# A change to a kernel

A Trainium2 kernel in raw Bass. Each change is traced through the code before it is run; then its result is given, and at the end why.

## The inputs

From the reference program:

~~~python
D_MODEL = 1024
BATCH = 1
SEQ = 1024
DEPTH = 1
DEC_BATCH = 8
DEC_SEQ = 16
PAST_LEN = 512
CHUNK = 64
RMS_EPS = 1e-6
L2_EPS = 1e-6
A_HEADS = 8
A_HEAD_DIM = 64
A_WIDTH = A_HEADS * A_HEAD_DIM
A_PREV_CHUNKS = 8
A_REACH = A_PREV_CHUNKS * CHUNK
A_BAND = A_REACH + CHUNK
MAX_REL = 128
B_HEADS = 4
B_DK = 128
B_DV = 128
B_KW = B_HEADS * B_DK
B_VW = B_HEADS * B_DV
B_CONV_CH = 2 * B_KW + B_VW
CONV_WIDTH = 4
D_FF = 4 * D_MODEL
IN_SPLIT_SIZES = (A_WIDTH, A_WIDTH, A_WIDTH, B_CONV_CH, B_VW, B_HEADS, B_HEADS, D_MODEL, D_MODEL)
IN_COLS = sum(IN_SPLIT_SIZES)
kernel_name = "hybrid_chunkband_attn_gated_deltanet_step"
_drawn_inputs = setup_inputs
def setup_inputs(seed: int = 0) -> dict:
    key = jax.random.key(seed)
    ks = jax.random.split(key, 24)
    f32 = jnp.float32
    cache_len = min(A_REACH, PAST_LEN)
    def nrm(k, shape, scale):
        return jax.random.normal(k, shape, f32) * scale
    def gain(k, shape):
        return 1.0 + 0.02 * jax.random.normal(k, shape, f32)
    return {
        'x_prompt': nrm(ks[0], (BATCH, SEQ, D_MODEL), 1.0),
        'x_sample': nrm(ks[1], (DEC_BATCH, DEC_SEQ, D_MODEL), 1.0),
        'cache_attn_k': nrm(ks[2], (DEPTH, DEC_BATCH, cache_len, A_HEADS, A_HEAD_DIM), 1.0),
        'cache_attn_v': nrm(ks[3], (DEPTH, DEC_BATCH, cache_len, A_HEADS, A_HEAD_DIM), 1.0),
        'state_conv': nrm(ks[4], (DEPTH, DEC_BATCH, CONV_WIDTH - 1, B_CONV_CH), 1.0),
        'state_delta': nrm(ks[5], (DEPTH, DEC_BATCH, B_HEADS, B_DK, B_DV), B_DK ** -0.5),
        'norm_mix_pre': gain(ks[6], (DEPTH, D_MODEL)),
        'w_in': nrm(ks[7], (DEPTH, D_MODEL, IN_COLS), D_MODEL ** -0.5),
        'rel_bias': nrm(ks[8], (DEPTH, A_HEADS, 2 * MAX_REL + 1), 0.2),
        'conv_w': nrm(ks[9], (DEPTH, CONV_WIDTH, B_CONV_CH), CONV_WIDTH ** -0.5),
        'a_log': jnp.log(jax.random.uniform(ks[10], (DEPTH, B_HEADS), f32, 1.0, 16.0)),
        'dt_bias': nrm(ks[11], (DEPTH, B_HEADS), 0.1),
        'delta_norm_w': gain(ks[12], (DEPTH, B_DV)),
        'w_proj_a': nrm(ks[13], (DEPTH, A_WIDTH, D_MODEL), A_WIDTH ** -0.5),
        'w_proj_b': nrm(ks[14], (DEPTH, B_VW, D_MODEL), B_VW ** -0.5),
        'w_out': nrm(ks[15], (DEPTH, D_MODEL, D_MODEL), D_MODEL ** -0.5),
        'norm_mix_post': gain(ks[16], (DEPTH, D_MODEL)),
        'norm_mlp_pre': gain(ks[17], (DEPTH, D_MODEL)),
        'w_up': nrm(ks[18], (DEPTH, D_MODEL, D_FF), D_MODEL ** -0.5),
        'w_down': nrm(ks[19], (DEPTH, D_FF, D_MODEL), D_FF ** -0.5),
        'norm_mlp_post': gain(ks[20], (DEPTH, D_MODEL)),
    }
def setup_inputs(seed=0):
    import zlib
    import numpy as np
    out = dict(_drawn_inputs(seed))
    spreads = {}
    factors = {'dt_bias': 3.915,
     'delta_norm_w': 37.28,
     'norm_mix_post': 10.265,
     'norm_mlp_pre': 37.399,
     'norm_mlp_post': 64.425,
     'rel_bias': 6.114,
     'cache_attn_k': 3.377}
    for name, (base, spread) in spreads.items():
        noise = np.random.default_rng([zlib.crc32(name.encode()), seed]).standard_normal(out[name].shape)
        drawn = base * np.exp(spread * noise) if base else spread * noise
        out[name] = __import__('jax').numpy.asarray(drawn.astype(out[name].dtype))
    for name, factor in factors.items():
        out[name] = (out[name] * factor).astype(out[name].dtype)
    return out
~~~

## The kernel

This version passes the check below. Parts that the changes do not touch are left out, as marked.

~~~python
import math
from contextlib import ExitStack
import concourse.bass as bass
from concourse import mybir
ALU = mybir.AluOpType
ACT = mybir.ActivationFunctionType
AX = mybir.AxisListType
F32 = mybir.dt.float32
F32R = mybir.dt.float32r
P = 128
D = 1024
DC = D // P
TP = 1024
NB, TS = 8, 16
T = TP + NB * TS
NT = T // P
NPT = TP // P
TG, NTG = 384, T // 384
AH, AD = 8, 64
AW = AH * AD
REACH = 512
NR = 128
HB, DK = 4, 128
CW = 4
CONV = 3 * HB * DK
# ... lines 26 to 33 left out
LEVELS = (1, 2, 4, 8, 16, 32)
WRING = 2
# ... lines 36 to 43 left out
def sems(env, tag, *names):
    made = [env.nc.alloc_semaphore(name=f"{tag}_{n}") for n in names]
    env.sems += made
    return made
def clear_sems(env):
    env.nc.clear_and_free_semaphores(env.sems)
    env.nc.all_engine_barrier()
    env.sems = []
def weight_pipe(env, tag, memory):
    w = Env()
    w.raw, w.hi, w.lo = memory
    w.landed = sems(env, tag, *[f"w_landed{i}" for i in range(WRING)])
    w.hi_made, w.lo_made, w.prod = sems(env, tag, "w_hi_made", "w_lo_made", "prod")
    return w
def slab_memory(env, tag, c):
    return [[c.enter_context(env.nc.sbuf_tensor(f"{tag}_{kind}{i}", [P, DC, P], dt)) for i in range(WRING)]
            for kind, dt in (("w_raw", F32), ("w_hi", F32R), ("w_lo", F32R))]
def load_slab(sp, w, i, s, src):
    sp.wait_ge(w.lo_made, 2 * i + s + 1)
    sp.dma_start(w.raw[s][:, :, :], src).then_inc(w.landed[s], 16)
def split_hi(act, w, i, s, last=None):
    act.wait_ge(w.landed[s], 16 * i + 16)
    act.wait_ge(*(last or (w.prod, NTG * (2 * i + s + 1))))
    act.activation(w.hi[s][:, :, :], w.raw[s][:, :, :], ACT.Copy).then_inc(w.hi_made, 1)
# ... lines 68 to 82 left out
def stage_norm_in(env):
    nc, I = env.nc, env.inp
    squared, rooted, inv, scaled, turned, gained, hi_made, lo_made, const, st_turned, st_copied, vec, gain_in = sems(
        env, "n", "squared", "rooted", "inv", "scaled", "turned", "gained", "hi_made", "lo_made",
        "const", "st_turned", "st_copied", "vec", "gain_in")
    xl = sems(env, "n", *[f"x_landed{t}" for t in range(NT)])
    RING = 4
    with ExitStack() as c:
# ... lines 91 to 96 left out
        st = c.enter_context(nc.sbuf_tensor("n_state", [NB * (CW - 1), CONV], F32))
        ps = [c.enter_context(nc.psum_tensor(f"n_ps{i}", [P, 4, P], F32)) for i in range(RING)]
# ... lines 99 to 108 left out
        def split(act, g):
            act.wait_ge(gained, g + 1)
            act.activation(out_of(env.x_hi, g), h[:, g % RING, :, :], ACT.Copy).then_inc(hi_made, 1)
        def gain(dve, g):
            dve.wait_ge(turned, g + 1)
# ... lines 114 to 124 left out
        def _(sp):
# ... lines 126 to 135 left out
            sp.dma_start(st[:, :], I["state_conv"].rearrange("l b w c -> (l b w) c")).then_inc(vec, 16)
# ... lines 137 to 223 left out
        def _(pe):
            pe.wait_ge(const, 3)
            for g in range(2 * NT):
# ... lines 227 to 233 left out
                last.then_inc(turned, 1)
# ... lines 235 to 239 left out
def stage_in_proj(env):
    nc, I = env.nc, env.inp
    with ExitStack() as c:
        w = env.w_in_pipe
        free, out_s0, out_s1, ab_made, conv_in, conv_y, conv_c, silued, ab_hi, ab_lo, tail, halo = sems(
            env, "i", "free", "sent0", "sent1", "ab_made", "conv_in", "conv_y", "conv_c", "silued",
            "ab_hi", "ab_lo", "tail", "halo")
        ab_rows, ab_read, gated, gact = sems(env, "i", "ab_rows", "ab_rows_read", "gates_dve", "gates_act")
# ... lines 248 to 252 left out
        at = env.arena
# ... lines 254 to 258 left out
        st = [staged(f"i_out{i}", [P, T]) for i in range(2)]
# ... lines 260 to 262 left out
        ps = [c.enter_context(nc.psum_tensor(f"i_ps{i}", [P, 512], F32)) for i in range(6)]
        ab_row = staged("i_ab_row", [2 * HB, T])
        at_, sp_m, sp_e = (staged(f"i_{name}", [P, 2 * NT, 2]) for name in ("at", "sp_m", "sp_e"))
        pab = c.enter_context(nc.psum_tensor("i_pab", [P, 2 * NT, 2 * HB], F32))
# ... lines 267 to 273 left out
        def _(sp):
# ... lines 275 to 279 left out
            for dst, row, sem in ((env.v, 2 * AW, env.v_in), (env.q, 0, env.qk_in), (env.k, AW, env.qk_in)):
# ... lines 281 to 295 left out
        def store(act, i, s):
            act.dma_start(env.proj[bass.ds((2 * i + s) * P, P), :], st[s][:, :]).then_inc(sent[s], 16)
        @block.scalar
        def _(act):
            act.wait_ge(ab_land, 16)
            act.activation(wab_hi[:, :, :], wab[:, :, :], ACT.Copy).then_inc(ab_hi, 1)
# ... lines 302 to 319 left out
            with act.Fori(NA // 2, NZ // 2) as i:
                for s in range(2):
# ... lines 322 to 325 left out
                    act.activation(st[s][:, :], y[s][:, :], ACT.Silu).then_inc(silued, 1)
# ... lines 327 to 337 left out
        def _(dve):
# ... lines 339 to 345 left out
            for g in range(NTG):
                dve.tensor_copy(ab_row[:, g * TG:(g + 1) * TG], ps[g][0:2 * HB, 0:TG]).then_inc(ab_read, 1)
            dve.wait_ge(ab_made, 1)
            for x in range(2):
                part = slice(64 * x, 64 * x + 64)
                src = pab[part, :, :].rearrange("i n (k q x) -> i x n k q", k=2, x=2)
                dve.tensor_copy(env.ab[part, :, :, :], src[:, x, :, :, :]).then_inc(tail, 1)
# ... lines 353 to 367 left out
            def plain(a, b):
                with dve.Fori(a, b) as i:
                    for s in range(2):
                        dve.wait_ge(sent[s], 16 * i + 16)
                        for g in range(NTG):
                            m = 3 * (2 * i + s) + g
                            dve.wait_ge(prod, m + 1 + CREDIT)
                            dve.tensor_copy(st[s][:, g * TG:(g + 1) * TG],
                                            ps[3 * s + g][:, 0:TG]).then_inc(free, 1)
            plain(0, NA // 2)
            dve.wait_ge(halo, 2)
            with dve.Fori(NA // 2, NZ // 2) as i:
                for s in range(2):
# ... lines 381 to 386 left out
                    for g in range(NTG):
                        m = 3 * (2 * i + s) + g
                        dve.wait_ge(prod, m + 1 + CREDIT)
                        if g < NTG - 1:
                            dve.tensor_copy(rp[s][:, hist + g * TG:hist + (g + 1) * TG],
                                            ps[3 * s + g][:, 0:TG]).then_inc(free, 1)
                        else:
                            rest = TP - g * TG
                            dve.tensor_copy(rp[s][:, hist + g * TG:hist + TP],
                                            ps[3 * s + g][:, 0:rest]).then_inc(conv_in, 1)
# ... lines 397 to 401 left out
                    dve.tensor_copy(env.conv_tail[:, bass.ds(cc, 1), 0:hist],
                                    rp[s][:, TP:TP + hist].unsqueeze(1)).then_inc(tail, 1)
                    dve.tensor_copy(env.conv_tail[:, bass.ds(cc, 1), hist:].rearrange("p a (b w) -> p (a b) w", w=hist),
                                    rs[s][:, :, TS:TS + hist]).then_inc(tail, 1)
# ... lines 406 to 426 left out
        def _(pe):
            pe.sem_inc(prod, CREDIT)
            pe.wait_ge(ab_lo, 1)
            for g in range(NTG):
                k = 0
                for cc in range(DC):
                    for a, b in ((wab_hi, env.x_lo), (wab_lo, env.x_hi), (wab_hi, env.x_hi)):
                        last = pe.matmul(ps[g][0:2 * HB, 0:TG], a[:, cc, :], b[:, cc, g * TG:(g + 1) * TG],
# ... lines 435 to 438 left out
            for n in range(2 * NT):
                first = TP + 64 * n if n < 2 else 64 * (n - 2)
                for x in range(2):
                    last = pe.matmul(pab[64 * x:64 * x + 64, n, :], ab_row[:, first:first + 64],
                                     env.ident[0:2 * HB, 0:2 * HB], start=True, stop=True)
            last.then_inc(ab_made, 1)
            with pe.Fori(0, HALF) as i:
                for s in range(2):
                    pe.wait_ge(w.lo_made, 2 * i + s + 1 + WRING)
                    for g in range(NTG):
                        m = 3 * (2 * i + s) + g
                        pe.wait_ge(free, m + 1)
                        last = slab_products(pe, w, s, env.x_hi, env.x_lo, ps[3 * s + g][:, 0:TG],
                                             range(DC), slice(g * TG, (g + 1) * TG))
                        last.then_inc(prod, 1)
def stage_attention(env):
    nc, I, O_ = env.nc, env.inp, env.out
    SC = AD ** -0.5
    KEYS = 5 * P
    STEP = AH + 1
    NU = NPT * STEP
    SR = 5
    HIST = CW - 1
    ROWS = (NB + 1) * HIST
    k_l0, v_l0, k_l1, v_l1 = sems(env, "a", "k_cache_landed0", "v_cache_landed0", "k_cache_landed1",
                                  "v_cache_landed1")
    k_landed, v_landed = (k_l0, k_l1), (v_l0, v_l1)
    rb_in, ext_out, hank_in, sb_in, picked = sems(env, "a", "rb_in", "ext_out", "hank_in", "sb_in", "picked")
    far_made, = sems(env, "a", "far_made")
    ext_made, pre_made, pre_a, pre_d, bias_made, saved = sems(
# ... lines 469 to 476 stand in the diff
        q, k, v = env.q, env.k, env.v
        vt = sb("v_tok", [P, NT, AW])
        k_out = nc.alloc_sbuf_tensor_at("a_k_out", [P, NT - NPT // 2, AW], F32, offset=env.ob_at)
        tail_out = nc.alloc_sbuf_tensor_at("a_tail_out", [ROWS, CONV], F32,
                                           offset=env.ob_at + 4 * (NT - NPT // 2) * AW)
        bias = sb("bias", [P, AH, KEYS])
        FAR = KEYS - 2 * P
        bias_s = sb("bias_s", [P, REACH + TS])
        bias_own = sb("bias_own", [P, 2 * P - TS])
        rb = sb("rb", [AH, 2 * NR + 1])
        spare = env.ob_at + 4 * (NT - NPT // 2) * AW + 4 * CONV
        ext = nc.alloc_sbuf_tensor_at("a_ext", [AH, 3 * P], F32, offset=spare)
        so = nc.alloc_sbuf_tensor_at("a_stream_out", [P, P], F32, offset=spare + 12 * P)
        assert spare + 16 * P <= env.tail_at
        kc = [sb(f"k_cache{i}", [P, 4, AW]) for i in range(2)]
        vc = [sb(f"v_cache{i}", [P, 4, AW]) for i in range(2)]
        kt = [sb(f"k_cache_t{i}", [P, 4, REACH]) for i in range(2)]
        hank = kt[0][:, :, :].rearrange("p a b -> p (a b)").rearrange("p (h m) -> p h m", m=2 * P)
        qd = [sb(f"q_diag{i}", [P, 4, 2 * TS]) for i in range(2)]
        late = env.c_at + 4 * CC * 256
        s = [sb(f"s{i}", [P, KEYS]) if i < 3 else nc.alloc_sbuf_tensor_at(
            f"a_s{i}", [P, KEYS], F32, offset=late + 4 * KEYS * (i - 3)) for i in range(SR)]
# ... lines 499 to 515 stand in the diff
            return b * STEP + AH
        def keys_of(u):
# ... lines 518 to 536 stand in the diff
            sp.wait_ge(ext_made, 2)
            sp.dma_start(scratch, ext[:, :]).then_inc(ext_out, 16)
            sp.wait_ge(ext_out, 16)
# ... lines 540 to 551 stand in the diff
                load_k(b)
                load_v(b)
            sp.wait_ge(pre_d, (NPRE) // 2)
            sp.wait_ge(pre_a, (NPRE + 1) // 2)
            for a, ts in ((0, TP), (P, 0)):
                sp.dma_start(env.c0[:, :, a:a + P], env.proj[3 * AW:3 * AW + CONV, ts:ts + P].rearrange(
                    "(c p) t -> p c t", p=P)).then_inc(env.c_in, 16)
            for h in range(AH):
                sp.dma_start(bias_s[h * TS:(h + 1) * TS, FAR:], bias[0:TS, h, FAR:FAR + P + TS]).then_inc(sb_in, 16)
            half = NPT // 2
            for name, src in (("k", k_out[:, 0:half, :]), ("v", vt[:, half:NPT, :])):
                sp.dma_start(O_[f"prompt_{name}"].rearrange("l a (t p) h d -> p (l a t) (h d)", p=P),
                             src).then_inc(saved, 16)
            for name, src in (("k", k_out[:, half, :]), ("v", vt[:, NPT, :])):
                sp.dma_start(O_[f"sample_{name}"].rearrange("l b t h d -> (l b t) (h d)"),
                             src).then_inc(saved, 16)
            sp.dma_start(O_["prompt_conv"].rearrange("l a w c -> (l a w) c"),
                         tail_out[0:HIST, :]).then_inc(saved, 16)
            sp.dma_start(O_["sample_conv"].rearrange("l b w c -> (l b w) c"),
                         tail_out[HIST:ROWS, :]).then_inc(saved, 16)
            for b in range(2, NB):
                load_k(b)
                load_v(b)
            sp.wait_ge(saved, 16 * 6)
            sp.wait_ge(env.c_in, 32)
        @block.gpsimd
        def _(pool):
# ... lines 579 to 584 left out
            for x in range(2):
                part = slice(64 * x, 64 * x + 64)
                step(pool.tensor_copy(env.cumc[part, :, :], env.cum[part, :, part]))
                step(pool.tensor_copy(env.levc[part, :, :], env.level[part, :, part]))
                step(pool.tensor_copy(env.identc[part, :], env.ident[part, part]))
                step(pool.tensor_copy(env.sel[:, x, :].rearrange("p (k q) -> p k q", q=2),
                                      env.ident[:, :].rearrange("p (q x r) -> p x r q", q=2, x=2)[:, x, 0:2, :]))
# ... lines 592 to 598 left out
            pool.wait_ge(sb_in, 16 * AH)
            pool.tensor_copy(bias_s[:, 0:FAR], bc(bias_s[:, FAR], 1, FAR)).then_inc(far_made, 1)
        def pre_read(eng, n, copy, sem):
            kind, t = PRE[n]
            eng.wait_ge(pre_made, n + 1)
            bank = banks[n % 4]
            if kind == "v":
                dst, src = vt[:, t, :], bank
            elif kind == "k":
                dst, src = k_out[:, t - NPT // 2, :], bank
            elif kind == "tail":
                dst, src = tail_out[:, t * 512:(t + 1) * 512], bank[0:ROWS, :]
            else:
                dst, src = bias[:, 2 * t:2 * t + 2, FAR:], bank.rearrange("p (h m) -> p h m", h=2)
            copy(dst, src).then_inc(sem, 1)
        @block.scalar
# ... lines 615 to 643 stand in the diff
                    if st >= SR:
                        act.wait_ge(r_made, st - SR + 1)
                    x = s[st % SR][:, 0:n]
                    act.activation(x, x, ACT.Exp, scale=-1.0, bias=nmax[:, st % SR:st % SR + 1],
                                   accum_out=rsum[:, st % SR:st % SR + 1]).then_inc(p_made, 1)
        @block.vector
        def _(dve):
            dve.wait_ge(rb_in, 16)
            dve.tensor_scalar(ext[:, 0:2 * P], rb[:, 1:2 * NR + 1], 1.0 / SC, None, ALU.mult).then_inc(ext_made, 1)
            dve.tensor_scalar(ext[:, 2 * P:3 * P], rb[:, 2 * NR:2 * NR + 1].to_broadcast([AH, P]), 1.0 / SC, None, ALU.mult
                              ).then_inc(ext_made, 1)
            for i in range(2):
                dve.memset(qd[i][:, :, :], 0.0).then_inc(qd_made, 1)
            dve.memset(bias_own[:, :], NEG).then_inc(bias_made, 1)
            for n in range(1, NPRE, 2):
                pre_read(dve, n, dve.tensor_copy, pre_d)
            dve.wait_ge(pre_a, (NPRE + 1) // 2)
            dve.wait_ge(pre_d, NPRE // 2)
            dve.memset(bias[0:64, :, KEYS - 64:], NEG).then_inc(bias_made, 1)
            dve.wait_ge(bias_made, 2)
# ... lines 664 to 673 stand in the diff
                    b, h, n, _ = keys_of(u)
                    W = n * P
                    if n > 2:
                        dve.wait_ge(far_made, 1)
                    dve.tensor_tensor_reduce(x[:, 0:W], ps[:, 0:W], bias[:, h, KEYS - W:], -SC, -NEG, ALU.add, ALU.min,
                                             least).then_inc(s_read, 1)
                else:
                    b = u // STEP
                    if b == 0:
                        dve.wait_ge(sb_in, 16 * AH)
                        dve.tensor_copy(bias_own[:, P - TS:P], bias_s[:, REACH:]).then_inc(bias_made, 1)
                        dve.wait_ge(far_made, 2)
                    dve.tensor_tensor_reduce(x[:, 0:REACH], ps[:, 0:REACH], bias_s[:, 0:REACH], -SC, -NEG, ALU.add, ALU.min,
                                             part[:, 0:1]).then_inc(s_part, 1)
                    dve.wait_ge(s_part, b + 1)
                    if b == 0:
                        dve.wait_ge(bias_made, 3)
                    dve.tensor_tensor_reduce(x[:, REACH:KEYS], ps[:, REACH:KEYS], bias_own[:, P - TS - TS * b:2 * P - TS - TS * b], -SC, part[:, 0:1],
                                             ALU.add, ALU.min, least).then_inc(s_read, 1)
            def recip(u):
                r = u % SR
                dve.wait_ge(p_made, u + 1)
                if u >= SR:
                    dve.wait_ge(p_scaled, u - SR + 1)
                dve.reciprocal(rinv[:, r:r + 1], rsum[:, r:r + 1]).then_inc(r_made, 1)
                dve.wait_ge(r_made, u + 1)
# ... lines 700 to 715 stand in the diff
                if st + 1 < NU and not prompt(st + 1):
                    b = (st + 1) // STEP
                    if n_qd == 2:
                        dve.wait_ge(qd_made, 2)
                    if b >= 2:
                        dve.wait_ge(s_made, stream(b - 2) + 1)
                    for half in range(2):
                        dve.tensor_copy(qd[b % 2][64 * half:64 * half + 64, :, TS * half:TS * half + TS],
                                        q[64 * half:64 * half + 64, :, TP + TS * b:TP + TS * (b + 1)]
                                        ).then_inc(qd_made, 1)
                    n_qd += 2
# ... lines 727 to 734 stand in the diff
                if n >= 4:
                    pe.wait_ge(pre_a if n % 2 == 0 else pre_d, (n - 4) // 2 + 1)
                bank = banks[n % 4]
                if kind == "bias" and t == 0:
                    pe.wait_ge(hank_in, 16)
                for i in range(4):
                    o = bank[:, i * P:(i + 1) * P]
                    if kind == "v":
                        last = pe.transpose(o, v[:, i, t * P:(t + 1) * P], env.ident[:, :])
                    elif kind == "k":
                        last = pe.transpose(o, k[:, i, t * P:(t + 1) * P], env.ident[:, :])
                    elif kind == "tail":
                        last = pe.transpose(bank[0:ROWS, i * P:(i + 1) * P], env.conv_tail[:, 4 * t + i, :],
                                            env.ident[:, :])
                    else:
                        h, half = 2 * t + i // 2, i % 2
                        last = pe.matmul(o, hank[:, h, (1 - half) * P:(2 - half) * P], env.flip[:, :],
                                         start=True, stop=True)
                last.then_inc(pre_made, 1)
# ... lines 754 to 825 stand in the diff
                if st < NU:
                    if not prompt(st):
# ... lines 828 to 840 stand in the diff
    NC = NT * 2
    SAMPLE = 2
    GROUPS = [range(a, min(a + 4, NC)) for a in range(0, NC, 4)]
    NG = len(GROUPS)
    def first_token(n):
        return TP + L * n if n < SAMPLE else L * (n - SAMPLE)
    def levels(n):
        return 4 if n < SAMPLE else len(LEVELS)
    def steps(n):
        return (["pair", "turn", "x0", "x0t"] + [f"{j}{x}" for j in range(1, levels(n)) for x in "ab"]
                + (["solve"] if n % 2 else []))
    STEPS = ["pair", "turn", "x0", "x0t"] + [f"{j}{x}" for j in range(1, len(LEVELS)) for x in "ab"] + ["solve"]
    def scan_places(g):
        out = {}
        ns = [n for n in GROUPS[g] if n >= SAMPLE]
        at = 0 if len(ns) == 4 or g + 1 == NG else 2
        for i, n in enumerate(ns):
            out.setdefault(STEPS[at + 2 * i], []).append(("scan", n, "read"))
            out.setdefault(STEPS[at + 2 * i + 1], []).append(("scan", n, "write"))
            out.setdefault(STEPS[at + 2 * i + 2], []).append(("scan", n, "out"))
        return out
    def finals(g):
        return [("fin", g, x) for x in ["mean", "norm"] + [f"turn{i}" for i in range(len(GROUPS[g]) // 2)]]
    def between(g):
        out = {s: [] for s in STEPS}
# ... lines 866 to 872 left out
        if g == 1:
            out["pair"] += [("heads", 2, "write"), ("heads", 3, "spread")]
# ... lines 875 to 892 left out
        last = GROUPS[-1]
# ... lines 894 to 898 left out
        kind, n, s = item
# ... lines 900 to 913 left out
        for kind in ("grp", "prep", "scan", "heads", "fin"):
# ... lines 915 to 918 left out
    for eng, what in (("pe", "products"), ("act", "moved"), ("dve", "combined"), ("pool", "masked")):
        for kind in ("grp", "prep", "scan", "heads", "fin"):
            sem[eng, kind], = sems(env, "d", f"{kind}_{what}")
# ... lines 922 to 932 left out
    c_in = sems(env, "d", "c_landed0", "c_landed1")
    z_in, sq_made, sq_read, gates, gsum, gexp, cleared, dstep, osq, own, sent, mem4_made = sems(
        env, "d", "z_landed", "sq_made", "sq_read", "gates", "gate_sums", "gate_exps", "cleared", "dstep", "o_squared",
        "state_sent", "states_sent", "member4")
    st_l, = sems(env, "d", "states_landed")
    ahead0, ahead1, ahead_hi = sems(env, "d", "slab0_landed", "slab1_landed", "slab0_hi")
    with ExitStack() as c:
        def sb(name, shape):
            return c.enter_context(nc.sbuf_tensor("d_" + name, shape, F32))
        def at(name, shape, offset):
            return nc.alloc_sbuf_tensor_at("d_" + name, shape, F32, offset=offset)
        C = [env.c0, at("c1", [P, CC, 4 * L], env.c_at + 4 * CC * 4 * L)]
# ... lines 945 to 952 left out
        KQ = [sb(f"kq{i}", [P, 2, 2, L]) for i in range(4)]
        M = [sb(f"m{i}", [P, len(LEVELS), 2, L]) for i in range(4)]
        X = [sb(f"x{i}", [P, 2, L]) for i in range(4)]
# ... lines 956 to 961 left out
        WU = [sb(f"wu{i}", [P, 512]) for i in range(8)]
        S, Sd = sb("state", [P, 2, 2, P]), sb("state_decayed", [P, 2, 2, P])
# ... lines 964 to 974 left out
        rows = sb("rows", [P, 4 * L])
# ... lines 976 to 1006 left out
        def _(sp):
# ... lines 1008 to 1039 left out
            dst = O_["prompt_delta"].rearrange("l a (q x) k v -> x k (l a q) v", x=2)
            for x in range(2):
                sp.dma_start(dst[x], S[:, x, :, :]).then_inc(own, 16)
# ... lines 1043 to 1046 left out
        def _(pool):
            for item in SCHED:
# ... lines 1049 to 1051 left out
                if kind == "grp":
# ... lines 1053 to 1063 left out
                    if n == 0:
                        did("pool", ins, item)
                        pool.memset(S[:, :, :, :].rearrange("p x q v -> p (x q v)"), 0.0).then_inc(cleared, 1)
# ... lines 1067 to 1069 left out
                elif s == "pair":
# ... lines 1071 to 1074 left out
                    K = KQ[k][:, :, 1, :]
                    ins = pool.tensor_tensor(M[k][:, 0:2, :, :], bc(K, 1, 2), bc(env.levc[:, 0:2, :], 2, 2), ALU.mult)
                elif s == "x0t":
                    k, nl = slot(n), levels(n)
                    K = KQ[k][:, :, 1, :]
# ... lines 1080 to 1100 left out
                elif s == "mask":
# ... lines 1102 to 1104 left out
                    for x in range(2):
                        src = WU[x][:, 0:256].rearrange("p (a f r t) -> p a f r t", a=4, f=2, r=2)
                        for r in range(2):
                            pool.tensor_copy(Wm[:, x, :, r, :, TS * r:TS * r + TS], src[:, :, :, r, :])
                    for cc in range(2):
                        src = C[0][:, 0:HB, L * cc:L * cc + L].rearrange("p h (f r t) -> p h f r t", f=2, r=2)
# ... lines 1111 to 1121 left out
        def _(act):
# ... lines 1123 to 1129 left out
            for item in SCHED:
# ... lines 1131 to 1133 left out
                if kind == "grp":
                    mine = GROUPS[n]
                    w = L * len(mine)
                    if s == "decay":
                        wait(act, "pe", *item)
                        if n >= 2:
                            wait(act, "dve", "prep", GROUPS[n - 2][-1], "pair")
# ... lines 1141 to 1211 left out
                else:
# ... lines 1213 to 1219 left out
                    if n == 1:
                        act.wait_ge(ahead0, 32)
                        act.activation(env.hi0[:, :, :], env.raw[0][:, :, :], ACT.Copy).then_inc(ahead_hi, 1)
                did("act", ins, item)
        @block.vector
        def _(dve):
# ... lines 1226 to 1239 left out
            dve.tensor_reduce(mem4[:, :], m8, AX.X, ALU.add).then_inc(mem4_made, 1)
            for item in SCHED:
# ... lines 1242 to 1261 left out
                elif kind == "prep":
# ... lines 1263 to 1282 left out
                    elif s == "x0":
                        wait(dve, "dve", "grp", n // 4, "cols")
                        wait(dve, "pool", "prep", n, "turn")
# ... lines 1286 to 1371 left out
        def _(pe):
# ... lines 1373 to 1379 left out
            for item in SCHED:
# ... lines 1381 to 1408 left out
                elif kind == "prep":
# ... lines 1410 to 1422 left out
                    elif s == "turn":
                        wait(pe, "dve", "prep", n, "pair")
# ... lines 1425 to 1429 left out
                    elif s == "x0":
                        wait(pe, "dve", "prep", n, "turn")
                        wait(pe, "pool", "prep", n, "turn")
# ... lines 1433 to 1458 left out
                    else:
                        for m in (n - 1, n):
                            wait(pe, "dve", "prep", m, f"{last_level(m)}b")
                            wait(pe, "dve", "prep", m, "turn")
                            wait(pe, "act", "prep", m, "turn")
# ... lines 1464 to 1472 left out
                elif kind == "scan":
# ... lines 1474 to 1488 left out
                    elif s == "write":
                        wait(pe, "dve", "scan", n, "read")
                        wait(pe, "dve", "prep", n, "turn")
                        for x, p in XP:
                            dst = Z0[:, 256 + p * P:256 + p * P + P] if x else Z2[:, p * P:p * P + P]
# ... lines 1494 to 1541 left out
def stage_tail(env):
    nc, I, O_ = env.nc, env.inp, env.out
# ... lines 1544 to 1564 left out
    land = sems(env, "t", "slab_landed0", "slab_landed1")
    hi_made, lo_made = sems(env, "t", "slab_hi", "slab_lo")
    act_hi, act_lo = sems(env, "t", "act_hi", "act_lo")
    g_in = sems(env, "t", *[f"gates_landed{i}" for i in range(G4)])
    sig, m_prod, m_free, m_scaled, m_sum, mh_made, ml_made = sems(
        env, "t", "sigmoids", "merge_products", "merge_free", "merge_scaled", "merge_sum", "merged_hi", "merged_lo")
    gain_in, gmlp_in, gout_in = sems(env, "t", "gain_landed", "gain_mlp_landed", "gain_out_landed")
    x_in = sems(env, "t", *[f"x_landed{i}" for i in range(XS)])
    r_out = sems(env, "t", *[f"resid_sent{i}" for i in range(XS)])
    o_prod, y0_made, sq0, base, sq1, root1, inv1, y_made, r_made, sq2, root2, inv2, h_made, turned, h_hi, h_lo = sems(
        env, "t", "o_products", "y0_made", "y0_squared", "y0_mean", "y1_squared", "root1", "inv1", "y_made",
        "resid_made", "resid_squared", "root2", "inv2", "h_made", "h_turned", "h_hi", "h_lo")
    up_made, up_read, f_sq, f_hi_made, f_lo_made, down_made, added = sems(
# ... lines 1578 to 1581 left out
    with ExitStack() as c:
        where = env.tail_at
        def at(name, shape, dt=F32, offset=None):
# ... lines 1585 to 1589 left out
        both = env.both
# ... lines 1591 to 1647 left out
        def group(g):
            return slice(g * TG, (g + 1) * TG)
# ... lines 1650 to 1652 left out
        def _(sp):
# ... lines 1654 to 1656 left out
            def load(n):
# ... lines 1658 to 1660 left out
                dst, sem = raw[n % 2], land[n % 2]
# ... lines 1662 to 1733 left out
        def _(pool):
            def split(n):
                key = SLABS[n]
                h, lo = made_in(key)
# ... lines 1738 to 2014 left out
        def _(pe):
            for i, (m, g) in enumerate(MSTEP):
# ... lines 2017 to 2020 left out
                h, lo = made_in(("m", m))
# ... lines 2022 to 2031 left out
            def turn(t):
                pe.wait_ge(h_made, t + 1)
                if t >= 2:
                    pe.wait_ge(h_lo, 2 * (t - 2) + 2)
                for k in range(DC):
                    last = pe.transpose(B[1 + 2 * (t % 2) + k // 4][:, (k % 4) * P:(k % 4 + 1) * P],
                                        tmp[t % TS3][:, k * P:(k + 1) * P], env.ident[:, :])
                last.then_inc(turned, 1)
            for o in range(2 * NT):
# ... lines 2041 to 2054 left out
                for cc in range(DC):
                    h, lo = (flat(x) for x in made_in(("w", 4 * half + cc // 2)))
# ... lines 2057 to 2083 left out
            def row_pair(i, d, first, last):
# ... lines 2085 to 2087 left out
                for a in range(2):
                    h, lo = (flat(x) for x in made_in(("d", i, a)))
# ... lines 2090 to 2133 left out
def build(nc, inp, out):
    with ExitStack() as ctx:
        env = Env()
        env.nc, env.inp, env.out, env.sems = nc, inp, out, []
        def sb(name, shape, dt=F32, c=ctx):
            return c.enter_context(nc.sbuf_tensor(name, shape, dt))
        env.ident = sb("ident", [P, P])
        env.eps = sb("eps", [P, 1])
        env.gains = sb("gains", [P, 1, DC])
        env.proj = nc.dram_tensor("proj", [sum(NSLAB) * P, T], F32).ap()
        env.resid = nc.dram_tensor("resid", [NT, P, D], F32).ap()
        env.arena = (nc.sbuf_base + 31) // 32 * 32
        env.both = sb("oa_ob", [P, DC, T])
        env.oa, env.ob = env.both[:, 0:4, :], env.both[:, 4:8, :]
        env.ob_at = env.arena + DC * T // 2 * 4
        env.tail_at = env.arena + DC * T * 4
        top = nc.sbuf_usable_end // 32 * 32 - 4 * SLAB
        env.raw = [nc.alloc_sbuf_tensor_at(f"t_raw{i}", [P, DC, P], F32, offset=top + i * SLAB) for i in range(2)]
        env.hi0, env.lo0 = (nc.alloc_sbuf_tensor_at(f"t_{kind}0", [P, DC, P], F32R, offset=top + (2 + i) * SLAB)
                            for i, kind in enumerate(("hi", "lo")))
        env.top = top
        with ExitStack() as mix:
# ... lines 2156 to 2172 left out
            with ExitStack() as qkv:
                with ExitStack() as xc:
# ... lines 2175 to 2179 left out
                    env.q, env.k, env.v = (
                        qkv.enter_context(nc.sbuf_tensor(n, [P, 4, T], F32, side="right")) for n in ("q", "k", "v"))
# ... lines 2182 to 2210 left out
~~~

## The check

Each version is built for the chip and then run in the instruction-level simulator with its race detector on. The run must end, and the outputs must be finite and agree with the reference within bounds. A version can fail by a data race, a semaphore race, a deadlock, NaN or inf, wrong values, a read of memory that it has not written, or a refusal by the build. The simulator fills memory that was never written with NaN and refuses most reads of bytes that still belong to an earlier tile. The race detector takes semaphore waits and drains, with what follows from them, as order. Queue order serves between TensorE's matmuls and transposes, except in the row-tile case below; on another engine it does not order a compute instruction's write after an earlier compute instruction's read, whatever the distance. It also counts as data races, when nothing orders them, two engines on one PSUM bank and 32-partition quadrant, reads included; two matmuls from different row tiles of one tiling mode into one bank and quadrant; and two Pool instructions in which different Q7 cores both read or both write the same 16 partitions, the cores being counted from each operand's start partition. A wait on an engine's compute instruction covers its earlier compute instructions. Most reads of SBUF or PSUM bytes last written under another tensor's name are refused, padding included.

## Change 1, to the kernel above

~~~diff
--- before.py
+++ after.py
@@ -469,8 +469,8 @@
         env, "a", "ext_made", "pre_made", "pre_read_act", "pre_read_dve", "bias_made", "saved")
     s_made, s_read, s_part, p_made, p_scaled = sems(
         env, "a", "s_made", "s_read", "s_part", "p_made", "p_scaled")
-    tr_made, tr_read, av_made, av_read, r_made, qd_made = sems(
-        env, "a", "tr_made", "tr_read", "av_made", "av_read", "r_made", "qd_made")
+    tr_made, tr_read, av_made, av_read, r_made, qd_made, tk_made, tk_read = sems(
+        env, "a", "tr_made", "tr_read", "av_made", "av_read", "r_made", "qd_made", "tk_made", "tk_read")
     with ExitStack() as c:
         def sb(name, shape):
             return c.enter_context(nc.sbuf_tensor("a_" + name, shape, F32))
@@ -499,17 +499,19 @@
         assert late + 8 * KEYS <= env.c_at + 16 * T
         nmax, rsum, rinv = sb("nmax", [P, SR]), sb("rsum", [P, SR]), sb("rinv", [P, SR])
         part = sb("part", [P, 1])
-        pt = [sb(f"p_t{i}", [P, KEYS]) for i in range(2)]
-        S = [c.enter_context(nc.psum_tensor(f"a_S{i}", [P, 1024], F32)) for i in range(2)]
-        TR = c.enter_context(nc.psum_tensor("a_TR", [P, 1024], F32))
-        O = [c.enter_context(nc.psum_tensor(f"a_O{i}", [P, 512], F32)) for i in range(2)]
+        pt = [sb(f"p_t{i}", [P, KEYS]) if i < 2 else nc.alloc_sbuf_tensor_at(
+            f"a_p_t{i}", [P, KEYS], F32, offset=env.ob_at + 4 * KEYS * (i - 2)) for i in range(4)]
+        S = c.enter_context(nc.psum_tensor("a_S", [P, 4 * KEYS], F32))
+        rest = c.enter_context(nc.psum_tensor("a_rest", [P, 3 * 512], F32))
+        TR, TK = rest[:, 0:KEYS], rest[:, KEYS:KEYS + 512]
+        O = [rest[:, KEYS + 512 + i * P:KEYS + 512 + (i + 1) * P] for i in range(2)]
         scratch = nc.dram_tensor("bias_ext", [AH, 3 * P], F32).ap()
         overlap = bass.AP(scratch.tensor, 0, [[1, P], [3 * P, AH], [1, 2 * P]])
         block = c.enter_context(nc.Block())
         PRE = ([("v", t) for t in range(NT)] + [("k", t) for t in range(NPT // 2, NT)]
                + [("tail", t) for t in range(CC // 4)] + [("bias", t) for t in range(AH // 2)])
         NPRE = len(PRE)
-        banks = [S[0][:, 0:512], S[0][:, 512:1024], S[1][:, 0:512], S[1][:, 512:1024]]
+        banks = [S[:, 512 * i:512 * i + 512] for i in range(4)]
         def prompt(u):
             return u % STEP < AH
         def stream(b):
@@ -518,19 +520,20 @@
             b, h = divmod(u, STEP)
             n = min(b + 1, 5)
             return b, h, n, (b - n + 1) * P
-        def jobs(st):
+        def scores_of(u):
+            return S[:, KEYS * (u % 4):KEYS * (u % 4) + KEYS]
+        def group(u):
+            return 5 * (u // STEP) + u % STEP // 2
+        def side_jobs(st):
+            b, h = divmod(st, STEP)
             out = []
-            if 0 <= st - 3 < NU:
-                out.append(("P", st - 3))
-            b, h = divmod(st, STEP)
-            if b and h == AH - 3:
-                out.append(("X", stream(b - 1)))
-            if b < NB and h in (AH - 4, AH - 2):
-                out.append(("K", 2 * b + (h == AH - 2)))
+            if b and h == AH - 1:
+                out.append(("X", b - 1))
+            if b < NB and AH - 5 <= h < AH - 1:
+                out.append(("K", 4 * b + h - AH + 5))
             return out
-        STEPS = NU + 6
-        order = [j for st in range(STEPS) for j in jobs(st)]
-        job = {j: n for n, j in enumerate(order)}
+        STEPS = NU + 8
+        side = {j: n for n, j in enumerate(j for st in range(STEPS) for j in side_jobs(st))}
         @block.sync
         def _(sp):
             sp.dma_start(rb[:, :], I["rel_bias"].rearrange("l h r -> (l h) r")).then_inc(rb_in, 16)
@@ -540,12 +543,12 @@
             sp.dma_start(hank, overlap).then_inc(hank_in, 16)
             def load_k(b):
                 if b >= 2:
-                    sp.wait_ge(tr_made, job["K", 2 * (b - 2) + 1] + 1)
+                    sp.wait_ge(tk_made, side["K", 4 * (b - 2) + 3] + 1)
                 sp.dma_start(kc[b % 2][:, :, :], I["cache_attn_k"][0, b].rearrange("(t p) h d -> p t (h d)", p=P)
                              ).then_inc(k_landed[b % 2], 16)
             def load_v(b):
                 if b >= 2:
-                    sp.wait_ge(av_made, stream(b - 2) + 1)
+                    sp.wait_ge(av_made, group(stream(b - 2)) + 1)
                 sp.dma_start(vc[b % 2][:, :, :], I["cache_attn_v"][0, b].rearrange("(t p) h d -> p t (h d)", p=P)
                              ).then_inc(v_landed[b % 2], 16)
             for b in range(2):
@@ -615,29 +618,32 @@
         def _(act):
             for n in range(0, NPRE, 2):
                 pre_read(act, n, lambda d, x: act.activation(d, x, ACT.Copy), pre_a)
-            def tr_out(j):
+            def turned(u):
+                n = keys_of(u)[2] * P if prompt(u) else KEYS
+                act.wait_ge(tr_made, u + 1)
+                if u == 2:
+                    act.wait_ge(saved, 16 * 6)
+                if u >= 4:
+                    act.wait_ge(av_made, group(u - 4) + 1)
+                act.activation(pt[u % 4][:, 0:n], TR[:, 0:n], ACT.Copy).then_inc(tr_read, 1)
+            def side_out(j):
                 kind, x = j
-                act.wait_ge(tr_made, job[j] + 1)
-                if kind == "P":
-                    n = keys_of(x)[2] * P if prompt(x) else KEYS
-                    if x >= 2:
-                        act.wait_ge(av_made, x - 1)
-                    dst, src = pt[x % 2][:, 0:n], TR[:, 0:n]
-                elif kind == "X":
-                    b = x // STEP
-                    turned = TR[:, 0:P].rearrange("p (j w q) -> p j w q", w=2, q=TS)
-                    act.activation(env.oa[0:64, :, TP + TS * b:TP + TS * (b + 1)], turned[0:64, :, 0, :], ACT.Copy)
-                    dst, src = env.oa[64:P, :, TP + TS * b:TP + TS * (b + 1)], turned[64:P, :, 1, :]
+                act.wait_ge(tk_made, side[j] + 1)
+                if kind == "X":
+                    stood = TK[:, 0:P].rearrange("p (j w q) -> p j w q", w=2, q=TS)
+                    act.activation(env.oa[0:64, :, TP + TS * x:TP + TS * (x + 1)], stood[0:64, :, 0, :], ACT.Copy)
+                    act.activation(env.oa[64:P, :, TP + TS * x:TP + TS * (x + 1)], stood[64:P, :, 1, :], ACT.Copy
+                                   ).then_inc(tk_read, 1)
                 else:
-                    b, half = divmod(x, 2)
+                    b, pair = divmod(x, 4)
                     if b >= 2:
                         act.wait_ge(s_made, stream(b - 2) + 1)
-                    dst = kt[b % 2][:, 2 * half:2 * half + 2, :].rearrange("p a b -> p (a b)")
-                    src = TR[:, :]
-                act.activation(dst, src, ACT.Copy).then_inc(tr_read, 1)
+                    act.activation(kt[b % 2][:, pair, :], TK[:, :], ACT.Copy).then_inc(tk_read, 1)
             for st in range(STEPS):
-                for j in jobs(st):
-                    tr_out(j)
+                if 0 <= st - 3 < NU:
+                    turned(st - 3)
+                for j in side_jobs(st):
+                    side_out(j)
                 if st < NU:
                     n = keys_of(st)[2] * P if prompt(st) else KEYS
                     act.wait_ge(s_read, st + 1)
@@ -664,10 +670,10 @@
             n_qd = 2
             def soft(u):
                 r = u % SR
-                x, ps = s[r], S[u % 2]
+                x, ps = s[r], scores_of(u)
                 dve.wait_ge(s_made, u + 1)
                 if u >= SR:
-                    dve.wait_ge(tr_made, job["P", u - SR] + 1)
+                    dve.wait_ge(tr_made, u - SR + 1)
                     dve.wait_ge(p_made, u - SR + 1)
                 least = nmax[:, r:r + 1]
                 if prompt(u):
@@ -700,16 +706,14 @@
                 x = s[r][:, 0:keys_of(u)[2] * P if prompt(u) else KEYS]
                 dve.tensor_scalar(x, x, rinv[:, r:r + 1], None, ALU.mult).then_inc(p_scaled, 1)
             def out(u):
+                dve.wait_ge(av_made, group(u) + 1)
                 if prompt(u):
                     b, h = divmod(u, STEP)
-                    half = slice(AD * (h % 2), AD * (h % 2) + AD)
-                    dve.wait_ge(av_made, u + 1)
-                    dve.tensor_copy(env.oa[half, h // 2, b * P:(b + 1) * P], O[u % 2][half, 0:P]).then_inc(av_read, 1)
+                    dve.tensor_copy(env.oa[:, h // 2, b * P:(b + 1) * P], O[group(u) % 2]).then_inc(av_read, 1)
                 else:
-                    dve.wait_ge(av_made, u + 1)
                     if u >= STEP:
-                        dve.wait_ge(tr_made, job["X", u - STEP] + 1)
-                    dve.tensor_copy(so[:, :], O[u % 2][:, 0:P]).then_inc(av_read, 1)
+                        dve.wait_ge(tk_made, side["X", u // STEP - 1] + 1)
+                    dve.tensor_copy(so[:, :], O[group(u) % 2]).then_inc(av_read, 1)
             for st in range(STEPS):
                 if st < NU:
                     soft(st)
@@ -727,8 +731,9 @@
                 u = st - 1
                 if 0 <= u < NU:
                     recip(u)
-                if 0 <= st - 5 < NU:
-                    out(st - 5)
+                u = st - 7
+                if 0 <= u < NU and (u % STEP % 2 or not prompt(u)):
+                    out(u)
         @block.tensor
         def _(pe):
             for n, (kind, t) in enumerate(PRE):
@@ -754,72 +759,78 @@
             pe.wait_ge(pre_a, (NPRE + 1) // 2)
             pe.wait_ge(pre_d, NPRE // 2)
             def scores_pair(u):
-                if u:
-                    pe.wait_ge(s_read, u)
+                if u >= 3:
+                    pe.wait_ge(s_read, u - 2)
                 b, h, n, k0 = keys_of(u)
-                for a in range(0, n * P, 512):
-                    z = min(n * P, a + 512)
+                at = [KEYS * ((u + i) % 4) for i in range(2)]
+                cut = [min(n * P, 512 - a % 512) for a in at]
+                for part in range(2):
                     for i in range(2):
                         half = slice(AD * i, AD * i + AD)
-                        last = pe.matmul(S[(u + i) % 2][:, a:z], q[half, h // 2, b * P:(b + 1) * P],
-                                         k[half, h // 2, k0 + a:k0 + z], start=True, stop=True)
-                        if z == n * P:
-                            last.then_inc(s_made, 1)
+                        lo, hi = ((0, cut[i]), (cut[i], n * P))[part]
+                        if lo < hi:
+                            ins = pe.matmul(S[:, at[i] + lo:at[i] + hi], q[half, h // 2, b * P:(b + 1) * P],
+                                            k[half, h // 2, k0 + lo:k0 + hi], start=True, stop=True)
+                            if hi == n * P:
+                                ins.then_inc(s_made, 1)
             def scores_stream(u):
-                pe.wait_ge(s_read, u - 1)
-                ps, b = S[u % 2], u // STEP
-                pe.wait_ge(tr_read, job["K", 2 * b + 1] + 1)
+                if u >= 4:
+                    pe.wait_ge(s_read, u - 3)
+                b, at = u // STEP, KEYS * (u % 4)
+                pe.wait_ge(tk_read, side["K", 4 * b + 3] + 1)
                 pe.wait_ge(qd_made, 2 + 2 * (b + 1))
+                cut = 512 - at % 512
+                for lo, hi in ((0, min(cut, REACH)), (cut, REACH)):
+                    for j in range(4):
+                        if lo < hi:
+                            pe.matmul(S[2 * TS * j:2 * TS * (j + 1), at + lo:at + hi], qd[b % 2][:, j, :],
+                                      kt[b % 2][:, j, lo:hi], start=True, stop=True)
                 for j in range(4):
-                    pe.matmul(ps[2 * TS * j:2 * TS * (j + 1), 0:REACH], qd[b % 2][:, j, :], kt[b % 2][:, j, :],
-                              start=True, stop=True)
-                for j in range(4):
-                    last = pe.matmul(ps[2 * TS * j:2 * TS * (j + 1), REACH:KEYS], qd[b % 2][:, j, :], k[:, j, TP:T],
+                    last = pe.matmul(S[2 * TS * j:2 * TS * (j + 1), at + REACH:at + KEYS], qd[b % 2][:, j, :], k[:, j, TP:T],
                                      start=True, stop=True)
                 last.then_inc(s_made, 1)
-            def turn(j):
+            def turn(u):
+                if u:
+                    pe.wait_ge(tr_read, u)
+                pe.wait_ge(p_scaled, u + 1)
+                for i in range(keys_of(u)[2] if prompt(u) else 5):
+                    last = pe.transpose(TR[:, i * P:(i + 1) * P], s[u % SR][:, i * P:(i + 1) * P], env.ident[:, :])
+                last.then_inc(tr_made, 1)
+            def side_turn(j):
                 kind, x = j
-                if job[j]:
-                    pe.wait_ge(tr_read, job[j])
-                if kind == "P":
-                    pe.wait_ge(p_scaled, x + 1)
-                    n = keys_of(x)[2] if prompt(x) else 5
-                    for i in range(n):
-                        last = pe.transpose(TR[:, i * P:(i + 1) * P], s[x % SR][:, i * P:(i + 1) * P],
+                if side[j]:
+                    pe.wait_ge(tk_read, side[j])
+                if kind == "X":
+                    pe.wait_ge(av_read, group(stream(x)) + 1)
+                    last = pe.transpose(TK[:, 0:P], so[:, :], env.ident[:, :])
+                else:
+                    b, pair = divmod(x, 4)
+                    pe.wait_ge(k_landed[b % 2], 16 * (b // 2 + 1))
+                    for t in range(4):
+                        last = pe.transpose(TK[:, t * P:(t + 1) * P], kc[b % 2][:, t, pair * P:(pair + 1) * P],
                                             env.ident[:, :])
-                elif kind == "X":
-                    pe.wait_ge(av_read, x + 1)
-                    last = pe.transpose(TR[:, 0:P], so[:, :], env.ident[:, :])
-                else:
-                    b, half = divmod(x, 2)
-                    pe.wait_ge(k_landed[b % 2], 16 * (b // 2 + 1))
-                    for i in range(8):
-                        pair, t = 2 * half + i // 4, i % 4
-                        last = pe.transpose(TR[:, i * P:(i + 1) * P], kc[b % 2][:, t, pair * P:(pair + 1) * P],
-                                            env.ident[:, :])
-                last.then_inc(tr_made, 1)
+                last.then_inc(tk_made, 1)
             def values_pair(u):
-                pe.wait_ge(tr_read, job["P", u + 1] + 1)
-                if u:
-                    pe.wait_ge(av_read, u)
+                pe.wait_ge(tr_read, u + 2)
+                if group(u) >= 2:
+                    pe.wait_ge(av_read, group(u) - 1)
                 b, h, n, k0 = keys_of(u)
                 for i in range(n):
                     for w in range(2):
-                        last = pe.matmul(O[(u + w) % 2][AD * w:AD * w + AD, 0:P],
+                        last = pe.matmul(O[group(u) % 2][AD * w:AD * w + AD, :],
                                          vt[:, k0 // P + i, (h + w) * AD:(h + w + 1) * AD],
-                                         pt[(u + w) % 2][:, i * P:(i + 1) * P], start=i == 0, stop=i == n - 1)
-                        if i == n - 1:
-                            last.then_inc(av_made, 1)
+                                         pt[(u + w) % 4][:, i * P:(i + 1) * P], start=i == 0, stop=i == n - 1)
+                last.then_inc(av_made, 1)
             def values_stream(u):
-                pe.wait_ge(tr_read, job["P", u] + 1)
-                pe.wait_ge(av_read, u - 1)
+                pe.wait_ge(tr_read, u + 1)
+                pe.wait_ge(av_read, group(u) - 1)
                 b = u // STEP
                 pe.wait_ge(v_landed[b % 2], 16 * (b // 2 + 1))
                 for i in range(5):
                     for j in range(4):
                         vals = vc[b % 2][:, i, j * P:(j + 1) * P] if i < 4 else vt[:, NPT, j * P:(j + 1) * P]
                         rows = slice(2 * TS * j, 2 * TS * (j + 1))
-                        last = pe.matmul(O[u % 2][rows, 0:P], pt[u % 2][:, i * P + 2 * TS * j:i * P + 2 * TS * (j + 1)],
+                        last = pe.matmul(O[group(u) % 2][rows, :], pt[u % 4][:, i * P + 2 * TS * j:i * P + 2 * TS * (j + 1)],
                                          vals, start=i == 0, stop=i == 4)
                 last.then_inc(av_made, 1)
             for st in range(STEPS):
@@ -828,13 +839,16 @@
                         scores_stream(st)
                     elif st % STEP % 2 == 0:
                         scores_pair(st)
-                u = st - 4
-                if 0 <= u < NU and prompt(u) and u % STEP % 2:
-                    values_pair(u - 1)
-                for j in jobs(st):
-                    turn(j)
-                if 0 <= u < NU and not prompt(u):
-                    values_stream(u)
+                u = st - 6
+                if 0 <= u < NU:
+                    if not prompt(u):
+                        values_stream(u)
+                    elif u % STEP % 2:
+                        values_pair(u - 1)
+                if 0 <= st - 3 < NU:
+                    turn(st - 3)
+                for j in side_jobs(st):
+                    side_turn(j)
 def stage_delta(env):
     nc, I, O_ = env.nc, env.inp, env.out
     L = 64
~~~

### Trace

1. Hunks in order.
 - Semaphores: tk_made and tk_read are added.
 - Buffers: pt grows to four, pt[2] and pt[3] at env.ob_at. S becomes one [P, 2560] PSUM tensor and rest one [P, 1536]. TR, TK and O become slices of rest, and banks become slices of S.
 - Helpers: scores_of, group and side_jobs replace jobs; STEPS = NU + 8.
 - SP: load_k waits tk_made, load_v waits av_made by group.
 - ACT: tr_out splits into turned (tr_read) and side_out (tk_read).
 - DVE: soft reads scores_of(u); out copies once per group, at lag 7.
 - PE: scores_pair waits `s_read, u - 2`, scores_stream waits `s_read, u - 3`. turn, side_turn, values_pair and values_stream are redone at new lags.

2. Space and bank map. S is 2560 × 4 = 10240 bytes, five banks. rest is 6144 bytes, three banks. The total is 16 KiB, all eight banks.
 - Score slots start at columns 0, 640, 1280, 1920. Slot 0 covers S banks 0 and 1, slot 1 banks 1 and 2, slot 2 banks 2 and 3, slot 3 banks 3 and 4.
 - In rest, TR is columns 0-639 (rest banks 0 and 1). TK is 640-1151 (rest banks 1 and 2). O[0] and O[1] are 1152-1407 (rest bank 2).
 - Neighbours therefore share banks, where the old code kept S[0], S[1], TR and each O in banks of their own.

3. Does any matmul cross a bank? `cut = min(n * P, 512 - a % 512)` gives 512, 384, 256, 128 for the slots at n = 5. The remainders are 128, 256, 384, 512 columns and each starts on a bank edge. In the stream, slot 3 writes 1920-2047, 2048-2431, then 2432-2559. TK transposes start at 640, 768, 896, 1024, and TR's fifth at 512. None crosses, so every output is legal.

4. Is pt[2] free when first written? k_out occupies 10240 bytes from env.ob_at; pt[2] and pt[3] take 5120. The reader is the k_out DMA, counted in saved, and `if u == 2: act.wait_ge(saved, 16 * 6)` precedes the first write, pt[3] following in the same ACT program. The six DMAs each add 16, so 96 is reached. SP issues them after waits on pre_a and pre_d only, and ACT finishes its own pre_reads before that point.

5. Do the counts hang? group gives 0,0,1,1,2,2,3,3,4 for units 0-8, then 5 for unit 9. av_made rises once per group, and out runs for odd h and the stream, so av_read matches.
 - At PE step st, values for x = st - 6 need out of group(x) - 2, whose last unit is at most x - 3. DVE does that at step x + 4, before st.
 - turned(u) at ACT step u + 3 waits av_made of unit u - 4. For even h that is issued at PE step u + 3, ahead of turn(u).
 - X at step 9x + 16 needs the out done at DVE step 9x + 15.
 No cycle appears.

6. Slot reuse: scores_pair(u) writes slots u and u + 1 mod 4. The latter last held u - 3, and `pe.wait_ge(s_read, u - 2)` means soft(0) to soft(u - 3) are done. The bytes are safe. Are the banks?
 Soft(u - 2) and soft(u - 1) may still be reading. In block 0, n = 1, the slots use columns 0-127, 640-767, 1280-1407 and 1920-2047, which are S banks 0, 1, 2, 3. Those are separate, so pair(2), which has no wait at all, closes.

7. Stream 8 is in slot 0, columns 0-639. It waits qd_made 4. DVE makes those copies in its step 7 after soft(7), so this stream is ordered behind soft(7).
 Next is pair(9), with n = 2 and slots 1 and 2. It writes 640-895, S bank 1. Its wait is s_read ≥ 7, soft(0) to soft(6). Soft(8) reads `ps[:, REACH:KEYS]`, columns 512-639, also S bank 1.
 Between stream 8 and pair 9, PE issues only turn(5), with tr_read 5 and p_scaled 6. p_scaled of unit 5 comes in DVE step 6, after soft(6). x = 2 gives no values, and h = 8 gives no side job. Nothing makes PE wait for soft(8), so PE writes and DVE reads share bank 1 on all four quadrants, unordered.

8. Later blocks repeat this without the stream. At n = 5, u = 38 (b = 4, h = 2) is slot 2 and writes from 1280, S bank 2. Soft(37) reads slot 1 up to column 1279, S bank 2 also. The wait s_read ≥ 36 covers only soft(35).

9. rest, first trips. K jobs run at steps 3, 4, 5, 6. At step 6, side_turn fills TK and raises tk_made to 4. ACT then reads `TK[:, :]`, including 1024-1151, rest bank 2, and raises tk_read to 4.
 At step 7 PE has no scores (7 is odd) and runs values_pair(0). Its wait is tr_read ≥ 2, meaning turned(1), which ACT does in step 4. group(0) = 0 gives no av_read wait. It writes O[0], columns 1152-1279, rest bank 2.
 Could another earlier PE wait cover the ACT read? turn(3) in step 6 waits tr_read 3 (ACT step 5) and p_scaled 4; side_turn waits tk_read 3. The fourth tk_read is first waited for by stream 8, one step later. So PE writes a bank that ACT may be reading, in every quadrant. This is met before step 7's finding.

10. Does the sharing really count? The Trainium skill's PSUM page states that two engines on one bank and quadrant collide even at disjoint columns, and that guarding must be by bank × quadrant. Byte-wise semaphores do not close it.
 TR's fifth transpose area (512-639) and TK share rest bank 1 similarly: once n = 5, a K side_turn right after turn(u) can meet ACT's TR copy. DVE's O copy against TK transposes is a further pair in rest bank 2.

11. Values: O halves land on partitions 0-63 and 64-127, separate quadrants, so interleaved start=True groups do not clear each other. One groups's copy to `env.oa[:, h // 2, ...]` matches h, h + 1 stacked. The O groups themselves run one after another. No numeric fault is seen.

12. Weighing: legality, space, counts and byte reuse hold. Bank sharing does not. values_pair(0) against ACT's read of TK is first, pair(9) against soft(8) is next, and both lack any ordering wait. The forecast is a data race through PSUM bank conflicts.

Verdict before the run: it fails with a data race (chance of passing: 4 in 100).

### Result

The version failed with a data race.

~~~text
PsumBankConflict: PSUM bank conflict (core 0): Activation READ(a_rest) and the earlier PE WRITE(a_rest) both use PSUM bank 7, partitions 0-31, and nothing orders them: the earlier instruction is PE instruction #3473 and engine Activation is only synchronized with PE instructions through #3472.
Prior Instruction I-3135 :  PE Matmult wait:S[a_tr_read]>=2 out=[dt.float32@a_rest_set+1152:[[1536, 64], [1, 128]]] in=[dt.float32@a_p_t0_set:[[640, 128], [1, 128]], dt.float32@a_v_tok_set:[[4608, 128], [1, 64]]] start_tensor_calc=True stop_tensor_calc=True tile_size=(128, 64) tile_position=(0, 0) 
Current Instruction I-1634 : ACT Activation wait:S[a_tk_made]>=4 out=[dt.float32@a_k_cache_t0_set+1536:[[2048, 128], [1, 512]]] in=[dt.float32@a_rest_set+640:[[1536, 128], [1, 512]], 0, 1, 0] func=ActivationFunctionType.Copy  update:S[a_tk_read]++1
~~~

## Trying a fix

Step 9 found it: matmul #3473 in `values_pair(0)` writes `a_rest`+1152 while ACT, at `tk_made` >= 4, reads +640 to 1151, both in bank 7. Steps 6 to 8 and 10 show the same slip elsewhere. Concurrently used regions that share a 32-partition quadrant need separate banks, and shared ones a whole-bank wait.

~~~diff
--- before.py
+++ after.py
@@ -504,6 +504,6 @@
         S = c.enter_context(nc.psum_tensor("a_S", [P, 4 * KEYS], F32))
         rest = c.enter_context(nc.psum_tensor("a_rest", [P, 3 * 512], F32))
-        TR, TK = rest[:, 0:KEYS], rest[:, KEYS:KEYS + 512]
-        O = [rest[:, KEYS + 512 + i * P:KEYS + 512 + (i + 1) * P] for i in range(2)]
+        TR, TK = rest[:, 0:KEYS], rest[:, 1024:1536]
+        O = [S[:, 2048 + i * P:2048 + (i + 1) * P] for i in range(2)]
         scratch = nc.dram_tensor("bias_ext", [AH, 3 * P], F32).ap()
         overlap = bass.AP(scratch.tensor, 0, [[1, P], [3 * P, AH], [1, 2 * P]])
@@ -522,5 +522,5 @@
             return b, h, n, (b - n + 1) * P
         def scores_of(u):
-            return S[:, KEYS * (u % 4):KEYS * (u % 4) + KEYS]
+            return S[:, 1024 * (u % 2):1024 * (u % 2) + KEYS]
         def group(u):
             return 5 * (u // STEP) + u % STEP // 2
@@ -760,8 +760,8 @@
             pe.wait_ge(pre_d, NPRE // 2)
             def scores_pair(u):
-                if u >= 3:
-                    pe.wait_ge(s_read, u - 2)
+                if u:
+                    pe.wait_ge(s_read, u)
                 b, h, n, k0 = keys_of(u)
-                at = [KEYS * ((u + i) % 4) for i in range(2)]
+                at = [1024 * ((u + i) % 2) for i in range(2)]
                 cut = [min(n * P, 512 - a % 512) for a in at]
                 for part in range(2):
@@ -775,7 +775,6 @@
                                 ins.then_inc(s_made, 1)
             def scores_stream(u):
-                if u >= 4:
-                    pe.wait_ge(s_read, u - 3)
-                b, at = u // STEP, KEYS * (u % 4)
+                pe.wait_ge(s_read, u - 1)
+                b, at = u // STEP, 1024 * (u % 2)
                 pe.wait_ge(tk_read, side["K", 4 * b + 3] + 1)
                 pe.wait_ge(qd_made, 2 + 2 * (b + 1))
@@ -813,6 +812,6 @@
             def values_pair(u):
                 pe.wait_ge(tr_read, u + 2)
-                if group(u) >= 2:
-                    pe.wait_ge(av_read, group(u) - 1)
+                if group(u):
+                    pe.wait_ge(av_read, group(u))
                 b, h, n, k0 = keys_of(u)
                 for i in range(n):
@@ -824,5 +823,5 @@
             def values_stream(u):
                 pe.wait_ge(tr_read, u + 1)
-                pe.wait_ge(av_read, group(u) - 1)
+                pe.wait_ge(av_read, group(u))
                 b = u // STEP
                 pe.wait_ge(v_landed[b % 2], 16 * (b // 2 + 1))
~~~

Scores alternate over two bank pairs; `O` takes the fifth bank of `S` and `TK` its own. That also parts the row tiles of `scores_pair` and restores ordered `s_made` increments: at slots 3 and 0 with n = 2 or 4, unit u + 1 signalled first. The new `av_read` wait at PE step x + 6 needs at most out(x - 1), in DVE step x + 6 after a soft that PE has already fed. Eight banks suffice; left-out DVE lines remain the main risk. Chance of passing: 86 in 100.

The patched version passed the check.

The run confirms the cure: no unordered bank sharing is left; it was not run on a chip. Given up are two of the four score slots, with the lead of the `s_read` waits. PE also no longer writes one of `O[0]` and `O[1]` while DVE reads the other, since they share a bank. One sentence needs correction: "Steps 6 to 8 and 10 show the same slip elsewhere". Step 6 clears pair(2); steps 7, 8 and 10 show it. No hunk was tested alone.

## Why change 1 failed

The deciding rule is that two engines may not use one bank and 32-partition quadrant at once, even on disjoint columns. The check states it, and so does the Trainium skill's PSUM page.

Before the change, TR and each O were tensors in banks of their own, so waits that counted bytes also separated the banks.

A chip is exposed too: the page reports a hardware error and wrong reads when such accesses overlap.

The trace in hindsight. The forecast was right, and step 9 decided it. Step 2's bank map and step 10's rule support it.

One false detail is in step 4: "SP issues them after waits on pre_a and pre_d only". SP's program also passes `sp.wait_ge(ext_made, 2)` and `sp.wait_ge(ext_out, 16)` first. Neither needs `turned`, so the step's result stands. Another is in step 1, which lists `turn` among the functions at new lags: it stays at `st - 3`, and nothing rests on that.

Steps 7 and 8 and step 10's further pairs recount correctly but were not reported by a run. The patched version has none of them: scores alternate between two bank pairs of S, `scores_pair` waits `s_read` for u, and TR, TK and O share no bank with each other.

At least two faults escaped the trace, and step 12's "counts and byte reuse hold" is too strong. In `scores_pair(11)`, n = 2, unit 12 ends in the first part and raises `s_made` to 12, while unit 11's columns 2048-2175 come in the second. soft(11) waits for 12 and could read them too early. In `scores_pair(36)`, n = 5, columns 640-1023 come from partitions 64-127 and 512-639 from partitions 0-63: two row tiles in S bank 1 with no wait between them. Both are counted from the code; no run reported either. The patched bank pairs remove both.

To carry over. When a change packs PSUM areas that had their own banks into one tensor, map each area to its 512-column fp32 banks. For every bank and 32-partition quadrant that two engines share, look for a wait between each engine's access and the other engine's next one, reads included, even where the columns are disjoint. Check row tiles in the same way, and check that a split output still signals its units in order.
